# A change to a kernel

A Trainium2 kernel in raw Bass. Each change is traced through the code before it is run; then its result is given, and at the end why.

## The inputs

From the reference program:

~~~python
D_MODEL = 1024
BATCH = 1
SEQ = 256
DEPTH = 1
N_META = 16
EPS = 1e-6
MLA_HEADS = 8
Q_LORA = 384
KV_LORA = 256
QK_NOPE = 64
QK_ROPE = 32
V_DIM = 64
ROPE_BASE = 10000.0
Q_BLOCK = 128
LRU_WIDTH = D_MODEL
LRU_BLOCKS = 8
LRU_BW = LRU_WIDTH // LRU_BLOCKS
CONV_WIDTH = 4
LRU_C = 8.0
N_EXPERTS = 32
TOP_K = 4
D_FF = D_MODEL
SWIGLU_ALPHA = 1.702
SWIGLU_LIMIT = 7.0
EXPERT_BLOCK = 128
OFF_CQ = 0
OFF_CKV = OFF_CQ + Q_LORA
OFF_KR = OFF_CKV + KV_LORA
OFF_RX = OFF_KR + QK_ROPE
OFF_RG = OFF_RX + LRU_WIDTH
OFF_GATE = OFF_RG + LRU_WIDTH
D_IN = OFF_GATE + 2 * D_MODEL
kernel_name = 'hybrid_mla_rglru_moe_meta'
_drawn_inputs = setup_inputs
def setup_inputs(seed: int = 0) -> dict:
    key = jax.random.key(seed)
    ks = jax.random.split(key, 32)
    f32 = jnp.float32
    def nrm(k, shape, scale):
        return jax.random.normal(k, shape, f32) * scale
    def gain(k, shape):
        return 1.0 + 0.01 * jax.random.normal(k, shape, f32)
    L = DEPTH
    a0 = jax.random.uniform(ks[13], (L, LRU_WIDTH), f32, 0.9, 0.999)
    return {
        'x': nrm(ks[0], (BATCH, SEQ, D_MODEL), 1.0),
        'meta_tokens': nrm(ks[1], (N_META, D_MODEL), 1.0),
        'norm_mix_g': gain(ks[2], (L, D_MODEL)),
        'w_in': nrm(ks[3], (L, D_MODEL, D_IN), D_MODEL ** -0.5),
        'b_gate': nrm(ks[4], (L, 2 * D_MODEL), 0.02),
        'q_norm_g': gain(ks[5], (L, Q_LORA)),
        'w_uq': nrm(ks[6], (L, Q_LORA, MLA_HEADS * (QK_NOPE + QK_ROPE)), Q_LORA ** -0.5),
        'kv_norm_g': gain(ks[7], (L, KV_LORA)),
        'w_ukv': nrm(ks[8], (L, KV_LORA, MLA_HEADS * (QK_NOPE + V_DIM)), KV_LORA ** -0.5),
        'w_ao': nrm(ks[9], (L, MLA_HEADS * V_DIM, D_MODEL), (MLA_HEADS * V_DIM) ** -0.5),
        'conv_w': nrm(ks[10], (L, CONV_WIDTH, LRU_WIDTH), CONV_WIDTH ** -0.5),
        'conv_b': nrm(ks[11], (L, LRU_WIDTH), 0.02),
        'w_rg_a': nrm(ks[12], (L, LRU_BLOCKS, LRU_BW, LRU_BW), LRU_BW ** -0.5),
        'b_rg_a': nrm(ks[14], (L, LRU_WIDTH), 0.02),
        'w_rg_x': nrm(ks[15], (L, LRU_BLOCKS, LRU_BW, LRU_BW), LRU_BW ** -0.5),
        'b_rg_x': nrm(ks[16], (L, LRU_WIDTH), 0.02),
        'rg_lambda': jnp.log(a0) - jnp.log1p(-a0),
        'w_ro': nrm(ks[17], (L, LRU_WIDTH, D_MODEL), LRU_WIDTH ** -0.5),
        'w_out': nrm(ks[18], (L, D_MODEL, D_MODEL), D_MODEL ** -0.5),
        'norm_ffn_g': gain(ks[19], (L, D_MODEL)),
        'w_router': nrm(ks[20], (L, D_MODEL, N_EXPERTS), D_MODEL ** -0.5),
        'b_router': nrm(ks[21], (L, N_EXPERTS), 0.01),
        'w_up': nrm(ks[22], (L, N_EXPERTS, D_MODEL, 2 * D_FF), D_MODEL ** -0.5),
        'b_up': nrm(ks[23], (L, N_EXPERTS, 2 * D_FF), 0.02),
        'w_down': nrm(ks[24], (L, N_EXPERTS, D_FF, D_MODEL), D_FF ** -0.5),
        'b_down': nrm(ks[25], (L, N_EXPERTS, D_MODEL), 0.02),
        'norm_final_g': gain(ks[26], (D_MODEL,)),
    }
def setup_inputs(seed=0):
    import zlib
    import numpy as np
    out = dict(_drawn_inputs(seed))
    spreads = {}
    factors = {'b_gate': 3.245,
     'q_norm_g': 4.503,
     'kv_norm_g': 3.686,
     'b_rg_a': 33.802,
     'b_rg_x': 13.977,
     'b_up': 5.218,
     'b_down': 20.99,
     'norm_final_g': 176.431,
     'conv_b': 3.084,
     'norm_ffn_g': 3.097,
     'b_router': 4.33}
    for name, (base, spread) in spreads.items():
        noise = np.random.default_rng([zlib.crc32(name.encode()), seed]).standard_normal(out[name].shape)
        drawn = base * np.exp(spread * noise) if base else spread * noise
        out[name] = __import__('jax').numpy.asarray(drawn.astype(out[name].dtype))
    for name, factor in factors.items():
        out[name] = (out[name] * factor).astype(out[name].dtype)
    return out
~~~

## The kernel

This version passes the check below. Parts that the changes do not touch are left out, as marked.

~~~python
import math
from contextlib import ExitStack
import numpy as np
import concourse.bass as bass
from concourse import mybir
F32 = mybir.dt.float32
I32 = mybir.dt.int32
ALU = mybir.AluOpType
ACT = mybir.ActivationFunctionType
AX_X = mybir.AxisListType.X
P = 128
D = 1024
N_META = 16
SEQ = 256
T = SEQ + N_META
# ... lines 16 to 18 left out
NOPE, ROPE, VD = 64, 32, 64
QD = NOPE + ROPE
# ... lines 21 to 23 left out
E = 32
TOP_K = 4
F = 1024
# ... lines 27 to 33 left out
KT = D // P
QT = Q_LORA // P
KVT = KV_LORA // P
TT = SEQ // P
# ... lines 38 to 42 left out
CAP = 64
BLOCKS = SEQ // CAP
UNROLL = 4
GROUPS = E // UNROLL
# ... lines 47 to 49 left out
NCOL = E * BLOCKS + UNROLL
# ... lines 51 to 58 left out
CA = {}
_n = 0
for _name, _w in (("ident", 128), ("ones", 128), ("mask", 272), ("rot", 32), ("cos", T), ("sin", T)):
# ... lines 62 to 64 left out
CB = {}
_n = 0
for _name, _w in (("upper", 128), ("slot_id", 128), ("pick", NCOL), ("block_base", NCOL)):
    CB[_name] = (_n, _n + _w)
    _n += _w
NCB = _n
def constants():
    a = np.zeros((P, NCA), np.float32)
    a[:, slice(*CA["ident"])] = np.eye(P, dtype=np.float32)
    a[:, slice(*CA["ones"])] = 1.0
    q, k = np.arange(P)[:, None], np.arange(P)[None, :]
    a[:, CA["mask"][0] + 144:CA["mask"][1]] = np.where(k <= q, 0.0, MASKED)
    half = ROPE // 2
    rot = np.zeros((ROPE, ROPE), np.float32)
# ... lines 79 to 81 left out
    a[NOPE:QD, slice(*CA["rot"])] = rot
    inv = (np.float32(ROPE_BASE) ** (-np.arange(0, ROPE, 2, dtype=np.float32) / np.float32(ROPE))).astype(np.float32)
    ang = np.arange(T, dtype=np.float32)[:, None] * inv[None, :]
    a[NOPE:QD, slice(*CA["cos"])] = np.tile(np.cos(ang).astype(np.float32).T, (2, 1))
    a[NOPE:QD, slice(*CA["sin"])] = np.tile(np.sin(ang).astype(np.float32).T, (2, 1))
    b = np.zeros((P, NCB), np.float32)
# ... lines 88 to 94 stand in the diff
    loads = [("in", 0, 256), ("in", 256, 256), ("in", 512, 160), ("in", OFF_RX, 256), ("in", OFF_RG, 256),
             ("uq", 0, 384), ("uq", 384, 384), ("ukv", 0, 1024), ("gates", 0, 2)]
    for p in range(1, 4):
        loads += [("in", OFF_RX + 256 * p, 256), ("in", OFF_RG + 256 * p, 256), ("gates", 2 * p, 2)]
    for p in range(5):
# ... lines 100 to 107 left out
def layer(nc, x_in, meta_in, vec_in, ca_in, cb_in, w_in, w_uq, w_ukv, w_ao, w_rg_a, w_rg_x, w_ro, w_out,
          norm_ffn_g, w_router, b_router, w_exp, b_up, b_down, norm_final_g, out):
    with ExitStack() as ctx:
        def sb(name, shape, dt=F32):
            return ctx.enter_context(nc.sbuf_tensor(name, shape, dt))
        def sem(name):
            return ctx.enter_context(nc.semaphore(name))
        ring = sb("ring", [P, SLOTS, SLOT])
        X = sb("X", [P, TT, D])
# ... lines 117 to 121 left out
        ps = ctx.enter_context(nc.psum_tensor("ps", [P, 8, 512], F32))
        at = [0]
        def view(n, start=None):
            a = at[0] if start is None else start
            if start is None:
                at[0] += n
            assert a + n <= WORK, (a, n)
            return work[:, a:a + n]
        xnT = view(KT * T).rearrange("p (k t) -> p k t", k=KT)
        qh = view(HEADS * SEQ).rearrange("p (h t) -> p h t", h=HEADS)
# ... lines 132 to 134 left out
        cq = view(QT * SEQ).rearrange("p (k t) -> p k t", k=QT)
        ckv_at = at[0]
        ckv = view(KVT * T).rearrange("p (k t) -> p k t", k=KVT)
        oT = view(4 * SEQ).rearrange("p (k t) -> p k t", k=4)
# ... lines 139 to 145 left out
        xg = view(2 * SEQ).rearrange("p (k t) -> p k t", k=2)
        ug = view(2 * SEQ).rearrange("p (k t) -> p k t", k=2)
        gel_at = at[0]
        gel = view(KT * SEQ).rearrange("p (k t) -> p k t", k=KT)
        PT = view(2 * 384, cq_at).rearrange("p (b k q) -> p b k q", b=2, k=3)
        S = view(2 * T, ckv_at).rearrange("p (b t) -> p b t", b=2)
        xs = view(3 * D, rg_at).rearrange("p (k d) -> p k d", k=3)
        metab = view(D, rg_at + 3 * D)
        sqq = view(QT * SEQ, rg_at + 4 * D - 768).rearrange("p (k t) -> p k t", k=QT)
        sqk = view(KVT * T, cq_at + 1312).rearrange("p (k t) -> p k t", k=KVT)
        rq = view(SEQ, rg_at + 1100)
        rk = view(T, rg_at + 1100 + SEQ)
        ropeu = view(2 * SEQ, gel_at + 6 * SEQ).rearrange("p (k t) -> p k t", k=2)
        q_at = KT * T
        vec_rows = view(P, q_at)[0:NVEC, :]
        mT = view(KT * SEQ, rg_at).rearrange("p (k t) -> p k t", k=KT)
        ta = view(4 * SEQ, rg_at + 2 * (T + 3) + 10 * T).rearrange("p (k t) -> p k t", k=4)
        at[0] = 0
        xn2 = view(TT * D).rearrange("p (i d) -> p i d", i=TT)
        gfin = view(D)
        posm = view(TT * NCOL).rearrange("p (i n) -> p i n", i=TT)
        gate = view(TT * NCOL).rearrange("p (i n) -> p i n", i=TT)
        lg = view(TT * E).rearrange("p (i e) -> p i e", i=TT)
        selm = view(TT * E).rearrange("p (i e) -> p i e", i=TT)
        tmp = view(6 * E).rearrange("p (k e) -> p k e", k=6)
        assert at[0] <= q_at + HEADS * SEQ
        at[0] = q_at + HEADS * SEQ
        gffn = view(D)
# ... lines 174 to 188 stand in the diff
        act_h = view(512)
        actT = view(512).rearrange("p (j t) -> p j t", j=4)
        y = view(512)
        assert at[0] <= gel_at
        hT_at = gel_at
        hT = view(KT * SEQ, hT_at).rearrange("p (i k t) -> p i k t", i=TT, k=KT)
        sqx = xn2
        sqf = view(TT * D, hT_at).rearrange("p (i d) -> p i d", i=TT)
        flag_i = sb("flag_i", [1, 1], I32)
        ident = ca[:, slice(*CA["ident"])]
        ones = ca[:, slice(*CA["ones"])]
        maskc = ca[:, slice(*CA["mask"])]
        rotm = ca[NOPE:QD, slice(*CA["rot"])]
        cosT = ca[NOPE:QD, slice(*CA["cos"])]
        sinT = ca[NOPE:QD, slice(*CA["sin"])]
        upper = cb[:, slice(*CB["upper"])]
        slot_id = cb[:, slice(*CB["slot_id"])]
        pick_e = cb[:, slice(*CB["pick"])]
        block_base = cb[:, slice(*CB["block_base"])]
# ... lines 208 to 236 left out
        cmax = col(2)
# ... lines 238 to 240 left out
        slot_loaded = [sem(f"slot_loaded{s}") for s in range(SLOTS)]
        weights_used = sem("weights_used")
        const_in, ident_in, vec_in_s, x_in0, x_in1 = (
            sem(n) for n in ("const_in", "ident_in", "vec_in_s", "x_in0", "x_in1"))
        meta_in_s, moe_in, bdn_in, gfin_in = (
            sem(n) for n in ("meta_in_s", "moe_in", "bdn_in", "gfin_in"))
        dve_chain = sem("dve_chain")
        vecT_done, vec_read, vec_ready, softplus_in, sp_exp = (
            sem(n) for n in ("vecT_done", "vec_read", "vec_ready", "softplus_in", "sp_exp"))
        hc_ready, ssx_set, x0_sumsq, x0_var, x0_std = (
            sem(n) for n in ("hc_ready", "ssx_set", "x0_sumsq", "x0_var", "x0_std"))
        x0s_ready, x_sumsq, x_var, x_std, rsx_ready = (
            sem(n) for n in ("x0s_ready", "x_sumsq", "x_var", "x_std", "rsx_ready"))
        x1s_ready, ms_ready, xT_done, xT_read, xT_read_dve = (
            sem(n) for n in ("x1s_ready", "ms_ready", "xT_done", "xT_read", "xT_read_dve"))
        xs_read = sem("xs_read")
        proj_done, proj_read, lora_sq, lora_sum, lora_var = (
            sem(n) for n in ("proj_done", "proj_read", "lora_sq", "lora_sum", "lora_var"))
        lora_std, lora_ready, krot_done, qrot_done, rope_ready = (
            sem(n) for n in ("lora_std", "lora_ready", "krot_done", "qrot_done", "rope_ready"))
        scores_done, scores_read, rowmax_ready, exp_done, probs_ready = (
            sem(n) for n in ("scores_done", "scores_read", "rowmax_ready", "exp_done", "probs_ready"))
        probsT_done, probsT_ready, attn_done, attn_ready = (
            sem(n) for n in ("probsT_done", "probsT_ready", "attn_done", "attn_ready"))
        conv_ready, gelu_arg, gelu_tanh, gelu_free, lru_tanh = (
            sem(n) for n in ("conv_ready", "gelu_arg", "gelu_tanh", "gelu_free", "lru_tanh"))
        lru_arg, lru_sqrt, recurrence_done = (
            sem(n) for n in ("lru_arg", "lru_sqrt", "recurrence_done"))
        branch_done, branch_read, out_done, h_half, h_sumsq = (
            sem(n) for n in ("branch_done", "branch_read", "out_done", "h_half", "h_sumsq"))
        h_var, h_std, xn2_ready = (
            sem(n) for n in ("h_var", "h_std", "xn2_ready"))
        wr_ready, hT_done, hT_ready, hT_ready2, logits_done = (
            sem(n) for n in ("wr_ready", "hT_done", "hT_ready", "hT_ready2", "logits_done"))
        mask_ready, gexp_done, pos_done, pos_done_read, gate_ready = (
# ... lines 276 to 283 stand in the diff
            sem(n) for n in ("lin_ready", "act_ready", "actT_done", "actT_ready", "y_ready"))
        scat_done, scat_added = (
            sem(n) for n in ("scat_done", "scat_added"))
        last_scat, last_added, f_sumsq, f_var, f_std = (
            sem(n) for n in ("last_scat", "last_added", "f_sumsq", "f_var", "f_std"))
        fin_ready, out_stored = (
            sem(n) for n in ("fin_ready", "out_stored"))
# ... lines 291 to 306 left out
        hosts = hosts[2:] + [("gr", i) for i in range(KT)]
# ... lines 308 to 314 left out
        def _(spe):
            for k in range(3):
                src = x_in[0, P * k:P * k + P, :] if k < 2 else meta_in[:, :]
                if k < 2:
                    spe.dma_start(X[:, k, :], src).then_inc((x_in0, x_in1)[k], 16)
# ... lines 320 to 322 left out
            for n, (kind, a, w) in enumerate(LOADS):
# ... lines 324 to 326 left out
                if kind == "in":
                    parts = [(KT * w, kview[:, :, a:a + w], KT)]
                elif kind == "ro":
                    parts = [(KT * w, w_ro[0].rearrange("(k p) n -> p k n", p=P)[:, :, a:a + w], KT)]
# ... lines 331 to 346 left out
            def expert_loads(it, i):
                for u in range(UNROLL):
                    for c in range(UNITS_E):
                        m = u * PER_EXPERT + SPAN * c
                        s = (M0 + m) % SLOTS
                        spe.wait_ge(weights_used, it * (UNROLL * PER_EXPERT) + (M0 + m - SLOTS + SPAN))
                        spe.dma_start(ring[:, s:s + SPAN, :].rearrange("p s n -> p (s n)"), w_exp[i * UNROLL + u, c, :, :])\
                           .then_inc(slot_loaded[s], 16)
            with spe.Fori(0, GROUPS) as it:
                expert_loads(it, it)
# ... lines 357 to 362 left out
            for i in range(TT):
                spe.wait_ge(fin_ready, i + 1)
                spe.dma_start(out[0, P * i:P * i + P, :], X[:, i, :]).then_inc(out_stored, 16)
            spe.wait_ge(out_stored, 16 * TT)
        @block.gpsimd
        def _(pool):
            pool.wait_ge(attn_ready, NU)
            pool.dma_start(gffn, norm_ffn_g[0:1, :].broadcast_to([P, D])).then_inc(moe_in, 16)
# ... lines 371 to 377 stand in the diff
            pool.wait_ge(h_half, 2 * TT)
            pool.dma_start(gfin, norm_final_g.rearrange("(a d) -> a d", a=1).broadcast_to([P, D])).then_inc(gfin_in, 16)
        @block.tensor
        def _(pe):
# ... lines 382 to 406 left out
            def project(job, c, width, lo, hi, part=0, last=False):
# ... lines 408 to 410 left out
                wv = ring[:, slot_of(n), 0:KT * w].rearrange("p (k n) -> p k n", k=KT)
                for k in range(KT):
                    ins = nc.tensor.matmul(ps[part:part + width, b, 0:hi - lo], wv[:, k, o:o + width],
                                           xnT[:, k, lo:hi], start=(k == 0), stop=(k == KT - 1))
# ... lines 415 to 421 left out
            nc.tensor.transpose(ps[:, 7, 0:NVEC], vec_rows, ident[0:NVEC, 0:NVEC]).then_inc(vecT_done, 1)
            for t in range(3):
                pe.wait_ge((x0s_ready, x1s_ready, ms_ready)[t], 1)
                for i in range(KT):
                    c = slice(P * i, P * i + P)
                    if t == 0 and i == 7:
                        pe.wait_ge(vec_read, 1)
                    if t < 2:
                        nc.tensor.transpose(ps[:, i, N_META + P * t:N_META + P * t + P], xs[:, t, c], ident)
                    else:
                        nc.tensor.transpose(ps[:, i, 0:N_META], xs[0:N_META, 2, c], ident[0:N_META, 0:N_META])\
                          .then_inc(xT_done, 1)
            pe.wait_ge(xT_read, KT // 2)
            pe.wait_ge(xT_read_dve, KT // 2)
# ... lines 436 to 582 left out
            for g in range(2):
# ... lines 584 to 589 left out
                for i in range(4):
                    b = branch_begin()
                    for k in range(4):
                        ins = nc.tensor.matmul(ps[:, b, 0:SEQ], wv[:, k, P * i:P * i + P], oT[:, k, :],
# ... lines 594 to 598 left out
            def turn_h(i):
                for k in range(KT):
                    if k % 4 == 0:
                        pe.wait_ge(h_half, 2 * i + k // 4 + 1)
                    ins = nc.tensor.transpose(ps[:, 4 + 2 * i + k // 4, P * (k % 4):P * (k % 4) + P],
                                              X[:, i, P * k:P * k + P], ident)
                    if k % 4 == 3:
                        ins.then_inc(hT_done, 1)
            def router(i):
                pe.wait_ge(hT_ready, i + 1)
                for k in range(KT):
                    if k == 4:
                        pe.wait_ge(hT_ready2, i + 1)
                    ins = nc.tensor.matmul(ps[:, i, 0:E], hT[:, i, k, :], wr[:, k, :], start=(k == 0), stop=(k == KT - 1))
# ... lines 613 to 637 left out
            router(0)
            turn_h(1)
            router(1)
            pe.wait_ge(mask_ready, 1)
            nc.tensor.matmul(ps[:, 2, 0:E], upper, selm[:, 0, :], start=True, stop=True)
# ... lines 643 to 664 stand in the diff
                    ins = nc.tensor.matmul(ps[:, 6 + c, :], gpickT[CAP * c:CAP * c + CAP, (u + 1) % 2, i, :],
                                           y[CAP * c:CAP * c + CAP, :], start=True, stop=True)
# ... lines 667 to 682 stand in the diff
                    n = it * UNROLL + u
                    w0 = u * PER_EXPERT
                    def loaded(m):
                        s = (M0 + m) % SLOTS
# ... lines 687 to 726 stand in the diff
                        wv = ring[:, s + t % SPAN, :].rearrange("p (k n) -> p k n", k=2)
                        for k in range(2):
                            f = 2 * t + k
                            g, j = f // 4, f % 4
                            for c in range(2):
                                ins = nc.tensor.matmul(ps[CAP * c:CAP * c + CAP, 5, :], actT[:, j, CAP * g:CAP * g + CAP],
# ... lines 733 to 737 left out
            with pe.Fori(0, GROUPS) as it:
                experts(it)
            with pe.If(over > 0):
                with pe.Fori(1, BLOCKS) as j:
                    with pe.Fori(0, GROUPS) as i:
                        experts(j * GROUPS + i)
                pe.wait_ge(y_ready, BLOCKS * E + 1)
                pe.wait_ge(scat_added, TT * BLOCKS * E + 1)
            pe.wait_ge(y_ready, E + 1)
            pe.wait_ge(scat_added, TT * E + 1)
            for i in range(TT):
                for c in range(2):
                    nc.tensor.matmul(ps[:, (6 if i == 0 else 0) + c, :], gpickT[CAP * c:CAP * c + CAP, 1, i, :],
                                     y[CAP * c:CAP * c + CAP, :], start=True, stop=True).then_inc(last_scat, 1)
        @block.scalar
        def _(act):
            act.dma_start(vec_rows, vec_in[:, :]).then_inc(vec_in_s, 16)
            act.dma_start(ca[:, 0:P], ca_in[:, 0:P]).then_inc(ident_in, 16)
            act.dma_start(ca[:, P:], ca_in[:, P:]).then_inc(const_in, 16)
            act.wait_ge(ssx_set, 1)
            nc.scalar.activation(dummy, dummy, ACT.Sqrt)
            act.wait_ge(x_in0, 16)
            nc.scalar.activation(xs[:, 0, :], X[:, 0, :], ACT.Square, accum_out=ssx[:, 0:1]).then_inc(x0_sumsq, 1)
# ... lines 761 to 763 left out
            nc.scalar.activation(xs[:, 1, :], X[:, 1, :], ACT.Square, accum_out=ssx[:, 1:2]).then_inc(x_sumsq, 1)
# ... lines 765 to 772 left out
            nc.scalar.activation(xs[0:N_META, 2, :], metab[0:N_META, :], ACT.Copy, scale=rsx[0:N_META, 2:3])\
              .then_inc(ms_ready, 1)
            act.wait_ge(vec_ready, 1)
            for i in range(0, KT, 2):
                act.wait_ge(xT_done, i + 1)
                nc.scalar.activation(xnT[:, i, :], ps[:, i, 0:T], ACT.Copy, scale=v("norm_mix_g", i)).then_inc(xT_read, 1)
            act.wait_ge(softplus_in, 1)
            nc.scalar.activation(sp[:, 0:8], sp[:, 0:8], ACT.Exp, scale=-1.0).then_inc(sp_exp, 1)
            def read(job):
# ... lines 782 to 785 left out
                if kind == "cq":
                    ins = nc.scalar.activation(cq[:, i, :], ps[:, b, 0:SEQ], ACT.Copy)
                elif kind == "ckv":
                    ins = nc.scalar.activation(ckv[:, i, :], ps[:, b, 0:T], ACT.Copy)
                elif kind == "kr":
                    ins = nc.scalar.activation(kh[NOPE:QD, 0, :], ps[NOPE:QD, b, 0:T], ACT.Copy)
                elif kind == "rx":
# ... lines 793 to 796 left out
                    ins = nc.scalar.activation(rxp[:, i % 2, CONV - 1:], ps[:, b, 0:T], ACT.Copy)
                elif kind == "q":
                    ins = nc.scalar.activation(qh[0:QD, i, :], ps[0:QD, b, 0:SEQ], ACT.Copy)
                elif kind == "k":
                    nc.scalar.activation(kh[0:NOPE, 2 * i, :], ps[0:NOPE, b, 0:T], ACT.Copy)
                    ins = nc.scalar.activation(kh[0:NOPE, 2 * i + 1, :], ps[NOPE:P, b, 0:T], ACT.Copy)
                elif kind == "v":
                    m = min(P, T - P * i)
                    ins = nc.scalar.activation(vtok[0:m, i, :], ps[0:m, b, :], ACT.Copy)
                elif kind == "rg":
                    if i >= 2:
                        act.wait_ge(gelu_free, i // 2)
                    nc.scalar.activation(ug[:, i % 2, :], ps[:, b, 0:SEQ], ACT.Square)
                    ins = nc.scalar.activation(xg[:, i % 2, :], ps[:, b, 0:SEQ], ACT.Copy)
# ... lines 811 to 826 left out
            def attention_read(s):
                if 1 <= s <= NU:
# ... lines 829 to 832 left out
                    nc.scalar.activation(PT[:, r % 2, 0:full, :],
                                         ps[:, 6, 0:P * full].rearrange("p (k q) -> p k q", k=full), ACT.Copy)
                    t, m = kts[-1]
                    nc.scalar.activation(PT[0:m, r % 2, t, :], ps[0:m, 6, P * t:P * t + P], ACT.Copy)\
                      .then_inc(probsT_ready, 1)
                if s >= 2:
# ... lines 839 to 842 left out
                    nc.scalar.activation(oT[o:o + VD, h // 2, P * b:P * b + P], ps[o:o + VD, 6, 3 * P:4 * P], ACT.Copy)\
# ... lines 844 to 886 left out
            for i in range(TT):
                act.wait_ge(h_half, 2 * i + 2)
                if i == 0:
                    nc.scalar.activation(sqx[:, i, :], X[:, i, :], ACT.Square, accum_out=ss2[:, i:i + 1])\
                      .then_inc(h_sumsq, 1)
                act.wait_ge(hT_done, 2 * i + 1)
                nc.scalar.activation(hT[:, i, 0:4, :], ps[:, 4 + 2 * i, :].rearrange("p (k t) -> p k t", k=4),
                                     ACT.Copy).then_inc(hT_ready, 1)
                if i == 1:
                    nc.scalar.activation(sqx[:, i, :], X[:, i, :], ACT.Square, accum_out=ss2[:, i:i + 1])\
                      .then_inc(h_sumsq, 1)
                act.wait_ge(h_var, i + 1)
                nc.scalar.activation(rs2[:, i:i + 1], ss2[:, i:i + 1], ACT.Sqrt).then_inc(h_std, 1)
# ... lines 900 to 927 stand in the diff
                experts(it)
            act.wait_ge(flag_ready, 1)
            over = act.value_load(flag_i[0:1, 0:1], min_val=0, max_val=1)
            with act.If(over > 0):
# ... lines 932 to 935 left out
            for i in range(TT):
                for c in range(2):
                    act.wait_ge(last_added, 2 * i + c + 1)
                    nc.scalar.activation(sqf[:, i, 512 * c:512 * c + 512], X[:, i, 512 * c:512 * c + 512], ACT.Square,
# ... lines 940 to 943 left out
        def _(dve):
# ... lines 945 to 953 left out
            V.tensor_scalar(ssx[:, 0:1], ssx[:, 0:1], 1.0 / D, EPS, ALU.mult, ALU.add).then_inc(x0_var, 1)
# ... lines 955 to 958 left out
            V.tensor_scalar(xs[:, 0, :], X[:, 0, :], rsx[:, 0:1], None, ALU.mult).then_inc(x0s_ready, 1)
            dve.wait_ge(x_sumsq, 1)
            V.tensor_scalar(ssx[:, 1:2], ssx[:, 1:2], 1.0 / D, EPS, ALU.mult, ALU.add).then_inc(x_var, 1)
            dve.wait_ge(x_std, 1)
            link(V.reciprocal(rsx[:, 1:2], rsx[:, 1:2]))
            V.tensor_scalar(xs[:, 1, :], X[:, 1, :], rsx[:, 1:2], None, ALU.mult).then_inc(x1s_ready, 1)
            dve.wait_ge(x_sumsq, 2)
            V.tensor_scalar(ssx[:, 2:3], ssx[:, 2:3], 1.0 / D, EPS, ALU.mult, ALU.add).then_inc(x_var, 1)
# ... lines 967 to 973 left out
            for i in range(1, KT, 2):
# ... lines 975 to 979 left out
            link(V.tensor_scalar(sp[:, 16:24], sp[:, 0:8], 2.0, None, ALU.add))
# ... lines 981 to 983 left out
            link(V.tensor_scalar(sp[:, 24:32], sp[:, 0:8], 1.0 / 17, 1.0 / 15, ALU.mult, ALU.add))
            for d in (13, 11, 9, 7, 5, 3, 1):
                link(V.tensor_tensor(sp[:, 24:32], sp[:, 24:32], sp[:, 0:8], ALU.mult))
                link(V.tensor_scalar(sp[:, 24:32], sp[:, 24:32], 1.0 / d, None, ALU.add))
            link(V.tensor_tensor(sp[:, 24:32], sp[:, 24:32], sp[:, 16:24], ALU.mult))
            link(V.tensor_scalar(sp[:, 8:16], sp[:, 8:16], 0.0, None, ALU.max))
            link(V.scalar_tensor_tensor(out=sp[:, 24:32], in0=sp[:, 24:32], scalar=2.0, in1=sp[:, 8:16],
                                        op0=ALU.mult, op1=ALU.add))
# ... lines 992 to 994 left out
            dve.wait_ge(xT_done, KT)
# ... lines 996 to 1016 left out
            V.tensor_scalar(rq, ps[:, 4, 0:SEQ], 1.0 / Q_LORA, EPS, ALU.mult, ALU.add).then_inc(lora_var, 1)
            V.tensor_scalar(rk, ps[:, 5, 0:T], 1.0 / KV_LORA, EPS, ALU.mult, ALU.add).then_inc(lora_var, 1)
# ... lines 1019 to 1056 left out
            def gelu_end(p):
                dve.wait_ge(gelu_tanh, p + 1)
                V.scalar_tensor_tensor(out=gel[:, 2 * p:2 * p + 2, :], in0=ug, scalar=1.0, in1=xg,
                                       op0=ALU.add, op1=ALU.mult).then_inc(gelu_free, 1)
            def recur_arg(p):
# ... lines 1062 to 1064 left out
                V.scalar_tensor_tensor(out=th, in0=tr, scalar=1.0, in1=th, op0=ALU.add, op1=ALU.mult).then_inc(lru_arg, 1)
            def recur(p):
# ... lines 1067 to 1069 left out
                V.tensor_tensor_scan(tr[:, 0, :], av[:, 0, :], ti[:, 0, :], 0.0, ALU.mult, ALU.add)
                link(V.tensor_tensor_scan(tr[:, 1, :], av[:, 1, :], ti[:, 1, :], 0.0, ALU.mult, ALU.add))
# ... lines 1072 to 1074 left out
            def softmax_in(s):
# ... lines 1076 to 1081 left out
                ins = V.scalar_tensor_tensor(out=S[:, k, 0:w], in0=ps[:, 4 + k, 0:w], scalar=SCALE,
                                             in1=maskc[:, T - w:T], op0=ALU.mult, op1=ALU.add)
                ins.then_inc(scores_read, 1)
                dve.wait_ge(scores_read, s + 1)
                link(V.tensor_reduce(mx[:, k:k + 1], S[:, k, 0:w], AX_X, ALU.max))
# ... lines 1087 to 1098 left out
            def merge_rec(i):
                dve.wait_ge(proj_read, JOB[("gr", i)] + 1)
                dve.wait_ge(branch_done, i + 1)
                V.scalar_tensor_tensor(out=mT[:, i, :], in0=ta[:, i % 4, :], scalar=1.0, in1=ps[:, (3, 7)[i % 2], 0:SEQ],
                                       op0=ALU.add, op1=ALU.mult).then_inc(branch_read, 1)
            def merge_attn(i):
                dve.wait_ge(proj_read, JOB[("ga", i)] + 1)
                dve.wait_ge(branch_done, KT + i + 1)
                link(V.scalar_tensor_tensor(out=ta[:, i % 4, :], in0=ta[:, i % 4, :], scalar=1.0,
                                            in1=ps[:, (3, 7)[i % 2], 0:SEQ], op0=ALU.add, op1=ALU.mult))
                V.tensor_tensor(mT[:, i, :], mT[:, i, :], ta[:, i % 4, :], ALU.add).then_inc(branch_read, 1)
# ... lines 1110 to 1128 left out
                if kind == "gr" and i % 2 == 1 and i > 1:
                    merge_rec(i - 3)
                    merge_rec(i - 2)
            merge_rec(KT - 2)
            merge_rec(KT - 1)
# ... lines 1134 to 1147 stand in the diff
                dve.wait_ge(logits_done, i + 1)
                link(V.scalar_tensor_tensor(out=lg[:, i, :], in0=ps[:, i, 0:E], scalar=rs2[:, i:i + 1], in1=brt,
                                            op0=ALU.mult, op1=ALU.add))
                return V.max(t8[:, i, :], lg[:, i, :])
            def normed(i):
                V.scalar_tensor_tensor(out=xn2[:, i, :], in0=X[:, i, :], scalar=rs2[:, i:i + 1], in1=gffn,
                                       op0=ALU.mult, op1=ALU.mult).then_inc(xn2_ready, 1)
            for i in range(TT):
# ... lines 1156 to 1158 left out
                    dve.wait_ge(weights_used, M0)
                for c in range(2):
                    xi = X[:, i, 512 * c:512 * c + 512]
                    ins = V.scalar_tensor_tensor(out=xi, in0=ps[:, 2 * i + c, :], scalar=0.5, in1=xi,
                                                 op0=ALU.mult, op1=ALU.add)
# ... lines 1164 to 1170 stand in the diff
                    dve.wait_ge(h_sumsq, i + 1)
                    V.tensor_scalar(ss2[:, i:i + 1], ss2[:, i:i + 1], 1.0 / D, EPS, ALU.mult, ALU.add).then_inc(h_var, 1)
                dve.wait_ge(hT_done, 2 * i + 2)
                V.tensor_copy(hT[:, i, 4:8, :], ps[:, 5 + 2 * i, :].rearrange("p (k t) -> p k t", k=4))\
                 .then_inc(hT_ready2, 1)
                if i == 1:
                    logits(0)
                    dve.wait_ge(h_sumsq, i + 1)
                    V.tensor_scalar(ss2[:, i:i + 1], ss2[:, i:i + 1], 1.0 / D, EPS, ALU.mult, ALU.add).then_inc(h_var, 1)
# ... lines 1180 to 1186 left out
            k4 = t8[:, :, TOP_K - 1:TOP_K].broadcast_to([P, TT, E])
            gt, eq, rank = (tmp[:, 2 * q:2 * q + 2, :] for q in range(3))
            V.tensor_tensor(eq, lg, k4, ALU.is_equal)
            link(V.tensor_tensor(gt, lg, k4, ALU.is_gt))
            link(V.tensor_reduce(ngt, gt, AX_X, ALU.add))
            for i in range(TT):
                ins = V.tensor_tensor_scan(rank[:, i, :], ones[:, 0:E], eq[:, i, :], ngt[:, i:i + 1], ALU.mult, ALU.add)
            link(ins)
            link(V.scalar_tensor_tensor(out=eq, in0=rank, scalar=TOP_K + 0.5, in1=eq, op0=ALU.is_lt, op1=ALU.mult))
            V.tensor_tensor(selm, gt, eq, ALU.add).then_inc(mask_ready, 1)
            normed(1)
            dve.wait_ge(mask_ready, 1)
            dve.wait_ge(pos_done, 1)
            link(V.scalar_tensor_tensor(out=rank, in0=ps[:, 2, 0:TT * E].rearrange("p (i e) -> p i e", i=TT), scalar=1.0,
                                        in1=selm, op0=ALU.add, op1=ALU.mult))
            for j in range(BLOCKS + 1):
                w = min(E, NCOL - E * j)
                bb = block_base[:, E * j:E * j + w].rearrange("p (a n) -> p a n", a=1).broadcast_to([P, TT, w])
                ins = V.scalar_tensor_tensor(out=posm[:, :, E * j:E * j + w], in0=rank[:, :, 0:w], scalar=-1.0,
                                             in1=bb, op0=ALU.add, op1=ALU.subtract)
                if j == 0:
                    link(ins)
                    pick_tokens(0)
            dve.wait_ge(gexp_done, TT)
            link(V.tensor_tensor(lg, lg, selm, ALU.mult))
            link(V.tensor_reduce(esum, lg, AX_X, ALU.add))
            link(V.reciprocal(esum, esum))
            for i in range(TT):
                for j in range(BLOCKS + 1):
                    w = min(E, NCOL - E * j)
                    ins = V.tensor_scalar(gate[:, i, E * j:E * j + w], lg[:, i, 0:w], esum[:, i:i + 1], None, ALU.mult)
            ins.then_inc(gate_ready, 1)
# ... lines 1219 to 1253 stand in the diff
            over = dve.value_load(flag_i[0:1, 0:1], min_val=0, max_val=1)
            with dve.If(over > 0):
                with dve.Fori(1, BLOCKS) as j:
                    with dve.Fori(0, GROUPS) as i:
                        experts(j * GROUPS + i)
            def add_last(i, c):
                dve.wait_ge(last_scat, 2 * i + c + 1)
                xi = X[:, i, 512 * c:512 * c + 512]
                V.tensor_tensor(xi, ps[:, (6 if i == 0 else 0) + c, :], xi, ALU.add).then_inc(last_added, 1)
            def final_var(i):
                dve.wait_ge(f_sumsq, 2 * i + 2)
                link(V.tensor_tensor(ssf[:, i:i + 1], ssh[:, 2 * i:2 * i + 1], ssh[:, 2 * i + 1:2 * i + 2], ALU.add))
                V.tensor_scalar(ssf[:, i:i + 1], ssf[:, i:i + 1], 1.0 / D, EPS, ALU.mult, ALU.add).then_inc(f_var, 1)
            def final_norm(i):
                dve.wait_ge(f_std, i + 1)
                link(V.reciprocal(rsf[:, i:i + 1], rsf[:, i:i + 1]))
                V.scalar_tensor_tensor(out=X[:, i, :], in0=X[:, i, :], scalar=rsf[:, i:i + 1], in1=gfin,
# ... lines 1271 to 1280 left out
_INS = ["x", "meta_tokens", "vec", "ca", "cb", "w_in", "w_uq", "w_ukv", "w_ao", "w_rg_a", "w_rg_x", "w_ro", "w_out",
        "norm_ffn_g", "w_router", "b_router", "w_exp", "b_up", "b_down", "norm_final_g"]
def kernel(**inputs):
    import concourse.bacc as _bacc
    from concourse.bass_utils import run_bass_kernel_spmd as _run
    arrays = {k: np.ascontiguousarray(np.asarray(a)) for k, a in inputs.items()}
    arrays["vec"] = np.concatenate([arrays[name].reshape(rows, P) for name, rows in VEC_ROWS], axis=0)
    arrays["ca"], arrays["cb"] = constants()
    up = arrays.pop("w_up")[0].reshape(E, KT // SPAN, SPAN, P, 2 * F).transpose(0, 1, 3, 2, 4)
    down = arrays.pop("w_down")[0].reshape(E, 4 // SPAN, 2 * SPAN, P, D).transpose(0, 1, 3, 2, 4)
    arrays["w_exp"] = np.concatenate([up.reshape(E, KT // SPAN, P, SPAN * SLOT), down.reshape(E, 4 // SPAN, P, SPAN * SLOT)],
# ... lines 1292 to 1298 left out
    args.append(nc.dram_tensor("out_0_dram", (1, SEQ, D), F32, kind="ExternalOutput").ap())
# ... lines 1300 to 1302 left out
~~~

## The check

Each version is built for the chip and then run in the instruction-level simulator with its race detector on. The run must end, and the outputs must be finite and agree with the reference within bounds. A version can fail by a data race, a semaphore race, a deadlock, NaN or inf, wrong values, a read of memory that it has not written, or a refusal by the build. The simulator fills memory that was never written with NaN and refuses most reads of bytes that still belong to an earlier tile.

## Change 1, to the kernel above

~~~diff
--- before.py
+++ after.py
@@ -88,7 +88,7 @@
     b[:, slice(*CB["upper"])] = np.triu(np.ones((P, P), np.float32), 1)
     b[:, slice(*CB["slot_id"])] = np.arange(P) % CAP
     n = np.arange(NCOL)
-    b[:E, slice(*CB["pick"])] = (n[None, :] % E == np.arange(E)[:, None])
+    b[:2 * E, slice(*CB["pick"])] = (n[None, :] % E == np.arange(2 * E)[:, None] % E)
     b[:, slice(*CB["block_base"])] = CAP * (n // E)
     return a, b
 def mixer_loads():
@@ -174,15 +174,14 @@
         wr = view(KT * E).rearrange("p (k e) -> p k e", k=KT)
         brt = view(E)
         cb = view(NCB)
-        bup = view(2 * F)
+        bup = view(F)
+        xeT = view(2 * KT * P).rearrange("p (b k t) -> p b k t", b=2, k=KT)
         assert at[0] <= ckv_at + KVT * T
         at[0] = ckv_at + KVT * T
         sel = view(2 * CAP).rearrange("p (b t) -> p b t", b=2)
-        pick = view(TT * CAP).rearrange("p (i t) -> p i t", i=TT)
+        pick = view(TT * P).rearrange("p (i u t) -> p i u t", i=TT, u=2)
         gpick = view(TT * P).rearrange("p (i t) -> p i t", i=TT)
         gpickT = view(2 * TT * P).rearrange("p (b i t) -> p b i t", b=2, i=TT)
-        xe = view(512)
-        xeT = view(512).rearrange("p (j t) -> p j t", j=4)
         hg = view(512)
         hl = view(512)
         sg = view(512)
@@ -276,8 +275,8 @@
             sem(n) for n in ("mask_ready", "gexp_done", "pos_done", "pos_done_read", "gate_ready"))
         gateT_done, flag_ready, pick_ready, route_ready = (
             sem(n) for n in ("gateT_done", "flag_ready", "pick_ready", "route_ready"))
-        y_zeroed, gather_done, xe_ready, xeT_done, xeT_ready = (
-            sem(n) for n in ("y_zeroed", "gather_done", "xe_ready", "xeT_done", "xeT_ready"))
+        y_zeroed, gather_done, xeT_ready = (
+            sem(n) for n in ("y_zeroed", "gather_done", "xeT_ready"))
         gpickT_done, gpickT_ready, hidden_read, glu_ready, sig_done = (
             sem(n) for n in ("gpickT_done", "gpickT_ready", "hidden_read", "glu_ready", "sig_done"))
         lin_ready, act_ready, actT_done, actT_ready, y_ready = (
@@ -371,7 +370,8 @@
             pool.dma_start(wr, w_router[0].rearrange("(k p) e -> p k e", p=P)).then_inc(moe_in, 16)
             pool.dma_start(brt, b_router[0:1, :].broadcast_to([P, E])).then_inc(moe_in, 16)
             pool.dma_start(cb, cb_in[:, :]).then_inc(moe_in, 16)
-            pool.dma_start(bup[0:E, :], b_up[0]).then_inc(moe_in, 16)
+            for b in range(2):
+                pool.dma_start(bup[E * b:E * b + E, :], b_up[0, :, F * b:F * b + F]).then_inc(moe_in, 16)
             pool.wait_ge(y_zeroed, 1)
             for c in range(2):
                 pool.dma_start(y[CAP * c:CAP * c + E, :], b_down[0, :, 512 * c:512 * c + 512]).then_inc(bdn_in, 16)
@@ -643,22 +643,23 @@
             nc.tensor.matmul(ps[:, 2, E:2 * E], ones, selm[:, 0, :], start=True, stop=False, skip_group_check=True)
             nc.tensor.matmul(ps[:, 2, E:2 * E], upper, selm[:, 1, :], start=False, stop=True, skip_group_check=True)\
               .then_inc(pos_done, 1)
-            nc.tensor.matmul(ps[:, 3, 0:E], ones, selm[:, 0, :], start=True, stop=False)
-            nc.tensor.matmul(ps[:, 3, 0:E], ones, selm[:, 1, :], start=False, stop=True).then_inc(pos_done, 1)
-            def gather():
-                for c in range(2):
+            nc.tensor.matmul(ps[:, 1, 64:64 + E], ones, selm[:, 0, :], start=True, stop=False)
+            nc.tensor.matmul(ps[:, 1, 64:64 + E], ones, selm[:, 1, :], start=False, stop=True).then_inc(pos_done, 1)
+            def gather(h):
+                for j in range(4):
                     for i in range(TT):
-                        ins = nc.tensor.matmul(ps[CAP * c:CAP * c + CAP, 2, :], pick[:, i, :],
-                                               xn2[:, i, 512 * c:512 * c + 512], start=(i == 0), stop=(i == TT - 1))
+                        ins = nc.tensor.matmul(ps[:, 2 + h, P * j:P * j + P], xn2[:, i, P * (4 * h + j):P * (4 * h + j) + P],
+                                               pick[:, i, :, :], start=(i == 0), stop=(i == TT - 1))
                 ins.then_inc(gather_done, 1)
-            def turn_route():
+            def turn_route(bank, o):
                 for i in range(TT):
-                    ins = nc.tensor.transpose(ps[:, 5, P * i:P * i + P], gpick[:, i, :], ident)
+                    ins = nc.tensor.transpose(ps[:, bank, o + P * i:o + P * i + P], gpick[:, i, :], ident)
                 ins.then_inc(gpickT_done, 1)
-            def turn_gathered():
-                for j in range(4):
-                    ins = nc.tensor.transpose(ps[:, 3, P * j:P * j + P], xe[:, P * j:P * j + P], ident)
-                ins.then_inc(xeT_done, 1)
+            def up_bias(par):
+                for q in range(4):
+                    c, b = q % 2, q // 2
+                    nc.tensor.matmul(ps[CAP * c:CAP * c + CAP, b, :], sel[E * b:E * b + E, par, :],
+                                     bup[E * b:E * b + E, 512 * c:512 * c + 512], start=True, stop=False)
             def scatter(u, i, it):
                 pe.wait_ge(scat_added, (it * UNROLL + u) * TT + (i + 1))
                 for c in range(2):
@@ -667,16 +668,16 @@
                 ins.then_inc(scat_done, 1)
             pe.wait_ge(xn2_ready, TT)
             pe.wait_ge(pick_ready, 1)
-            gather()
+            gather(0)
+            gather(1)
             pe.wait_ge(gate_ready, 1)
             for i in range(TT):
                 ins = nc.tensor.transpose(ps[:, 4, P * i:P * i + P], gate[:, i, 0:P], ident)
             ins.then_inc(gateT_done, 1)
-            pe.wait_ge(xe_ready, 1)
+            pe.wait_ge(route_ready, 1)
+            turn_route(4, SEQ)
             pe.wait_ge(pos_done_read, 1)
-            turn_gathered()
-            pe.wait_ge(route_ready, 1)
-            turn_route()
+            up_bias(0)
             pe.wait_ge(bdn_in, 32)
             def experts(it):
                 for u in range(UNROLL):
@@ -687,40 +688,35 @@
                         before = sum(32 if LOADS[q][0] == "gates" else 16 for q in range(s, M0, SLOTS))
                         pe.wait_ge(slot_loaded[s], it * (16 * UNROLL * PER_EXPERT // SLOTS) + (before + 16 * (m // SLOTS + 1)))
                         return s
-                    pe.wait_ge(hidden_read, n + 1)
-                    for q in range(4):
-                        c, b = q % 2, q // 2
-                        nc.tensor.matmul(ps[CAP * c:CAP * c + CAP, b, :], sel[0:E, u % 2, :],
-                                         bup[0:E, 512 * q:512 * q + 512], start=True, stop=False)
-                    pe.wait_ge(xeT_ready, n + 1)
                     for k in range(KT):
+                        if u % 2 == 0 and k % 4 == 0:
+                            pe.wait_ge(xeT_ready, n + (k // 4 + 1))
                         if k % SPAN == 0:
                             s = loaded(w0 + k)
-                        g, j = k // 4, k % 4
                         for q in range(4):
                             c, b = q % 2, q // 2
-                            ins = nc.tensor.matmul(ps[CAP * c:CAP * c + CAP, b, :], xeT[:, j, CAP * g:CAP * g + CAP],
+                            ins = nc.tensor.matmul(ps[CAP * c:CAP * c + CAP, b, :], xeT[:, u // 2, k, CAP * (u % 2):CAP * (u % 2) + CAP],
                                                    ring[:, s + k % SPAN, 512 * q:512 * q + 512], start=False, stop=(k == KT - 1))
                         if k % SPAN == SPAN - 1:
                             ins.then_inc(weights_used, SPAN)
                         if k == 1:
                             pe.wait_ge(y_ready, n + 1)
                             scatter(u, 0, it)
-                        if k == 4:
-                            scatter(u, 1, it)
+                    if u % 2 == 0:
+                        pe.wait_ge(pick_ready, it * (UNROLL // 2) + (u // 2 + 2))
+                    pe.wait_ge(gpickT_ready, n + 1)
+                    gather(u % 2)
                     pe.wait_ge(route_ready, n + 2)
-                    pe.wait_ge(xe_ready, n + 1)
-                    gather()
-                    pe.wait_ge(gpickT_ready, n + 1)
-                    turn_route()
+                    pe.wait_ge(hidden_read, n + 1)
+                    up_bias((u + 1) % 2)
                     pe.wait_ge(act_ready, n + 1)
                     for j in range(4):
                         ins = nc.tensor.transpose(ps[:, 4, P * j:P * j + P], act_h[:, P * j:P * j + P], ident)
                     ins.then_inc(actT_done, 1)
-                    pe.wait_ge(xe_ready, n + 2)
-                    turn_gathered()
+                    scatter(u, 1, it)
+                    pe.wait_ge(xeT_ready, n + 2)
+                    turn_route(3 - u % 2, 0)
                     pe.wait_ge(actT_ready, n + 1)
-                    pe.wait_ge(gpickT_ready, n + 2)
                     for t in range(4):
                         if t % SPAN == 0:
                             s = loaded(w0 + KT + t)
@@ -900,28 +896,32 @@
             act.wait_ge(mask_ready, 1)
             for i in range(TT):
                 nc.scalar.activation(lg[:, i, :], lg[:, i, :], ACT.Exp, bias=nm1[:, i:i + 1]).then_inc(gexp_done, 1)
-            act.wait_ge(gather_done, 1)
-            nc.scalar.activation(xe, ps[:, 2, :], ACT.Copy).then_inc(xe_ready, 1)
+            for h in range(2):
+                act.wait_ge(gather_done, h + 1)
+                nc.scalar.activation(xeT[:, 0, 4 * h:4 * h + 4, :], ps[:, 2 + h, :].rearrange("p (j t) -> p j t", j=4),
+                                     ACT.Copy).then_inc(xeT_ready, 1)
             act.wait_ge(gateT_done, 1)
             nc.scalar.activation(gpickT[:, 1, :, :], ps[:, 4, 0:SEQ].rearrange("p (i t) -> p i t", i=TT),
                                  ACT.Copy).then_inc(y_ready, 1)
             act.wait_ge(gpickT_done, 1)
-            nc.scalar.activation(gpickT[:, 0, :, :], ps[:, 5, 0:SEQ].rearrange("p (i t) -> p i t", i=TT),
+            nc.scalar.activation(gpickT[:, 0, :, :], ps[:, 4, SEQ:2 * SEQ].rearrange("p (i t) -> p i t", i=TT),
                                  ACT.Copy).then_inc(gpickT_ready, 1)
             def experts(it):
                 for u in range(UNROLL):
                     n = it * UNROLL + u
+                    h = u % 2
                     act.wait_ge(glu_ready, n + 1)
                     nc.scalar.activation(sg, hg, ACT.Sigmoid, scale=ALPHA).then_inc(sig_done, 1)
-                    act.wait_ge(gather_done, n + 2)
-                    act.wait_ge(xeT_done, n + 1)
-                    nc.scalar.activation(xe, ps[:, 2, :], ACT.Copy).then_inc(xe_ready, 1)
-                    act.wait_ge(gpickT_done, n + 2)
-                    nc.scalar.activation(gpickT[:, (u + 1) % 2, :, :], ps[:, 5, 0:SEQ].rearrange("p (i t) -> p i t", i=TT),
-                                         ACT.Copy).then_inc(gpickT_ready, 1)
+                    act.wait_ge(gather_done, n + 3)
+                    nc.scalar.activation(xeT[:, 1 - u // 2, 4 * h:4 * h + 4, :],
+                                         ps[:, 2 + h, :].rearrange("p (j t) -> p j t", j=4), ACT.Copy).then_inc(xeT_ready, 1)
                     act.wait_ge(actT_done, n + 1)
                     nc.scalar.activation(actT, ps[:, 4, :].rearrange("p (j t) -> p j t", j=4), ACT.Copy)\
                       .then_inc(actT_ready, 1)
+                    act.wait_ge(gpickT_done, n + 2)
+                    nc.scalar.activation(gpickT[:, (u + 1) % 2, :, :],
+                                         ps[:, 3 - h, 0:SEQ].rearrange("p (i t) -> p i t", i=TT),
+                                         ACT.Copy).then_inc(gpickT_ready, 1)
                     act.wait_ge(weights_used, n * PER_EXPERT + (M0 + PER_EXPERT))
                     nc.scalar.activation(y, ps[:, 5, :], ACT.Copy).then_inc(y_ready, 1)
             with act.Fori(0, GROUPS) as it:
@@ -1134,14 +1134,14 @@
             for i in range(KT):
                 merge_attn(i)
             def pick_tokens(n):
-                for i in range(TT):
-                    ins = V.tensor_scalar(pick[:, i, :], slot_id[:, 0:CAP], posm[:, i, bass.ds(n, 1)], None, ALU.is_equal)
-                ins.then_inc(pick_ready, 1)
+                at_slot = slot_id.rearrange("p (i u t) -> p i u t", i=1, u=2).broadcast_to([P, TT, 2, CAP])
+                wanted = posm[:, :, bass.ds(n, 2)].rearrange("p i (u t) -> p i u t", t=1).broadcast_to([P, TT, 2, CAP])
+                V.tensor_tensor(pick, at_slot, wanted, ALU.is_equal).then_inc(pick_ready, 1)
             def route(n, par):
                 for i in range(TT):
                     V.tensor_scalar(gpick[:, i, :], slot_id, posm[:, i, bass.ds(n, 1)], gate[:, i, bass.ds(n, 1)],
                                     ALU.is_equal, ALU.mult)
-                V.tensor_scalar(sel[0:E, par, :], ones[0:E, 0:CAP], pick_e[0:E, bass.ds(n, 1)], None, ALU.mult)\
+                V.tensor_scalar(sel[0:2 * E, par, :], ones[0:2 * E, 0:CAP], pick_e[0:2 * E, bass.ds(n, 1)], None, ALU.mult)\
                  .then_inc(route_ready, 1)
             t8 = top8.rearrange("p (i k) -> p i k", i=TT)
             def logits(i):
@@ -1164,7 +1164,7 @@
                     ins.then_inc(h_half, 1)
                 if i == 0:
                     V.memset(y, 0.0).then_inc(y_zeroed, 1)
-                    dve.wait_ge(moe_in, 16 * 5)
+                    dve.wait_ge(moe_in, 16 * 6)
                     g8 = vec[:, VEC_AT["norm_ffn_g"]:VEC_AT["norm_ffn_g"] + KT].rearrange("p (k a) -> p k a", a=1)
                     V.tensor_tensor(wr, wr, g8.broadcast_to([P, KT, E]), ALU.mult).then_inc(wr_ready, 1)
                 if i == 0:
@@ -1219,35 +1219,34 @@
             dve.wait_ge(gate_ready, 1)
             route(0, 0)
             dve.wait_ge(pos_done, 2)
-            V.tensor_reduce(cmax[:, 0:1], ps[:, 3, 0:E], AX_X, ALU.max).then_inc(pos_done_read, 1)
+            V.tensor_reduce(cmax[:, 0:1], ps[:, 1, 64:64 + E], AX_X, ALU.max).then_inc(pos_done_read, 1)
             dve.wait_ge(pos_done_read, 1)
             link(V.tensor_scalar(cmax[:, 1:2], cmax[:, 0:1], CAP + 0.5, None, ALU.is_gt))
             V.tensor_copy(flag_i[0:1, 0:1], cmax[0:1, 1:2]).then_inc(flag_ready, 1)
-            dve.sem_inc(hidden_read, 1)
             dve.sem_inc(scat_added, 1)
-            dve.wait_ge(xeT_done, 1)
-            V.tensor_copy(xeT, ps[:, 3, :].rearrange("p (j t) -> p j t", j=4)).then_inc(xeT_ready, 1)
+            def add_scattered(n, i):
+                dve.wait_ge(scat_done, n * TT + (i + 1))
+                xi = X[:, i, :].rearrange("p (c n) -> p c n", c=2)
+                V.tensor_tensor(xi, ps[:, 6:8, :], xi, ALU.add).then_inc(scat_added, 1)
             def experts(it):
                 for u in range(UNROLL):
                     n = it * UNROLL + u
+                    if u % 2 == 0:
+                        dve.wait_ge(gather_done, n + 2)
+                        pick_tokens(n + 2)
                     dve.wait_ge(gpickT_done, n + 1)
-                    pick_tokens(n + 1)
                     route(n + 1, (u + 1) % 2)
-                    for i in range(TT):
-                        dve.wait_ge(scat_done, n * TT + (i + 1))
-                        xi = X[:, i, :].rearrange("p (c n) -> p c n", c=2)
-                        V.tensor_tensor(xi, ps[:, 6:8, :], xi, ALU.add).then_inc(scat_added, 1)
+                    add_scattered(n, 0)
                     dve.wait_ge(weights_used, n * PER_EXPERT + (M0 + KT))
                     V.tensor_scalar(hg, ps[:, 0, :], LIMIT, None, ALU.min).then_inc(glu_ready, 1)
                     V.tensor_scalar(hl, ps[:, 1, :], LIMIT, -LIMIT, ALU.min, ALU.max).then_inc(hidden_read, 1)
-                    dve.wait_ge(hidden_read, n + 2)
+                    dve.wait_ge(hidden_read, n + 1)
                     V.scalar_tensor_tensor(out=hl, in0=hl, scalar=1.0, in1=hg, op0=ALU.add, op1=ALU.mult)\
                      .then_inc(lin_ready, 1)
                     dve.wait_ge(lin_ready, n + 1)
                     dve.wait_ge(sig_done, n + 1)
                     V.tensor_tensor(act_h, hl, sg, ALU.mult).then_inc(act_ready, 1)
-                    dve.wait_ge(xeT_done, n + 2)
-                    V.tensor_copy(xeT, ps[:, 3, :].rearrange("p (j t) -> p j t", j=4)).then_inc(xeT_ready, 1)
+                    add_scattered(n, 1)
             with dve.Fori(0, GROUPS) as it:
                 experts(it)
             dve.wait_ge(flag_ready, 1)
~~~

### Trace

1. The hunks, in order.
- `pick` constant: rows 0..63, one-hot on `n % E`, repeated.
- Views: `bup` [64,1024]; `xeT` [P,2,8,128], moved below `ckv_at + KVT*T`; `pick` [P,2,2,64]; `xe` gone.
- `xe_ready` and `xeT_done` removed.
- Pool: two `bup` loads; `moe_in` target 96.
- PE: counts to `ps[:,1,64:96]`; `gather(h)` to bank 2+h; `turn_route(bank,o)`; `up_bias(par)`; loop reordered.
- ACT: copies banks 2/3 to `xeT`; `gpickT` read from bank 4 or 3-h.
- DVE: `pick_tokens` for two experts; `sel` 64 rows; `cmax` from bank 1; `add_scattered` split; the initial `hidden_read` increment dropped.

2. Space and `moe_in`. The first region loses 1024 floats of `bup` and gains 2048 of `xeT`. The limit of its assert depends on lines left out. The new `xeT` lies over the old tail of `bup` and 1024 floats beyond; its first write follows `gather_done` 1, hence `xn2_ready`, after the mixer. DMAs on `moe_in`: gffn, wr, brt, cb, bup twice, 6×16 = 96, as in `16 * 6`.

3. Semaphore totals after trip n. `gather_done`: 2 from the prologue, n+3 after trip n. `xeT_ready` runs likewise. `pick_ready`: 1, plus one per even trip; trip 0 waits 2, trip 2 waits 3, trip 4 waits 2+2 = 4. `hidden_read`: n+1 from `hl` of trip n, the value both PE and DVE wait on. `gpickT_done` and `gpickT_ready`: n+2 after trip n. `scat_added`: 1+2(n+1); `scatter(u,0)` needs 2n+1, `scatter(u,1)` needs 2n+2. Trip 31 ends at 65 = `TT * E + 1`.

4. Is there a cycle? Trip 0 on DVE: `gather_done` 2 (prologue), pick, `gpickT_done` 1, route, `scat_done` 1 (PE at k=1), `weights_used` M0+8, hg, hl, `sig_done` 1, act_h, `scat_done` 2. On PE: `gather(0)` needs pick 2 and `gpickT_ready` 1; `up_bias` needs route 2 and hidden 1; transposes need `act_ready` 1; `scatter(0,1)` needs `scat_added` 2, given earlier; `xeT_ready` 2 is from the prologue. Trip 1: DVE waits `gpickT_done` 2, given by PE's trip 0 `turn_route`. PE's `xeT_ready` 3 comes from ACT's trip 1-earlier copy, that is trip 0's, after `gather_done` 3. Trip 2 needs `xeT_ready` 3 and 4, from ACT trips 0 and 1. No wait depends on a later instruction of its own chain.

5. `pick` and `xeT` buffers. `pick_tokens(n+2)` waits `gather_done` n+2, the `gather(1)` of trip n-1, the last reader of the old pair. Trips 0,1 read `xeT[:,0]` and ACT fills `xeT[:,1]`; trips 2,3 reverse this. ACT's trip 2 write to buffer 0 follows `gather_done` 5, behind trip 1's matmuls; the tensor engine page of the Trainium skill states that matmuls start and end in program order. Last trip: `ds(32,2)`, or `ds(128,2)` at n = 126, stays below NCOL = 132.

6. Banks 2 and 3 in the loop. Trip n: `gather` writes bank 2+h, `turn_route` writes 3-h. Trip 0's `turn_route` to bank 3 waits `xeT_ready` 2, the prologue read of bank 3. Trip 1's `gather(1)` to bank 3 waits `gpickT_ready` 2, ACT's read of it. Trip 1's `turn_route` to bank 2 waits `xeT_ready` 3, ACT's trip 0 read. Trip 2's `gather(0)` waits `gpickT_ready` 3. The alternation is closed by those two waits. Within `gather`, each j group finishes its two matmuls before the next `start`.

7. Banks 5, 6, 7, `y`, `gpickT`. The down projection to bank 5 follows `y_ready` n+1. ACT rewrites `y` after `weights_used` of the down matmuls, which follow `scatter(u,1)`. ACT writes `gpickT[(u+1)%2]` after `gpickT_done` n+2, issued after both scatters that read that half. `scatter(u,0)` waits for the previous trip's second add. Bank 4 transposes follow PE's `actT_ready` wait of the trip before; on trip 0 `gpickT_ready` 1 covers the prologue reads.

8. `gpick` and `sel`. `route(n+1)` waits `gpickT_done` n+1, so the earlier `turn_route` is complete; that instruction also follows the `up_bias` that read the same `sel` parity. PE's `route_ready` n+2 precedes both readers. The increment sits on the `sel` instruction behind the `gpick` writes in the strict FIFO vector queue.

9. `up_bias`. Rows 32..63 of `sel` and `bup` (b=1) write bank 1, rows 0..31 write bank 0: different row tiles, different banks. Both operands start at partition 32b. `bup[32:64]` holds columns 1024..2047, the old q = 2,3. In the loop it waits `hidden_read` n+1, after hg and hl have read banks 0 and 1. In the prologue it waits `pos_done_read` 1, after `cmax` read bank 1. The next up matmuls have `start=False` and add onto the bias, with no other `start` on banks 0/1 between.

10. Count matmuls in bank 1. `router(1)` writes `ps[:,1,0:32]`, which `logits(1)` reads. The new matmuls follow `mask_ready` 1, which follows `selm`, built from `lg` through linked DVE steps. The `logits(1)` call is in lines left out; `selm` needs both tiles, so the read precedes.

11. Prologue `gather(0)` into bank 2. DVE reads `ps[:,2,0:64]` for `rank`, linked, then `pick_tokens(0)`; PE waits `pick_ready` 1. Bank 3 was last read in the `h_half` stage, before the second half of `turn_h(1)`, which waits `h_half` 4. Both are ordered.

12. Prologue bank 4. PE writes `ps[:,4,0:256]` with the gate transposes and increments `gateT_done`. ACT then runs `wait_ge(gateT_done, 1)` and reads `ps[:, 4, 0:SEQ]`, incrementing `y_ready`. PE next runs `wait_ge(route_ready, 1)` and `turn_route(4, SEQ)`, writing `ps[:,4,256:512]` on all 128 partitions. Does anything put ACT's read before that write? `route_ready` 1 comes from DVE's `route(0, 0)`, which waits only on `gate_ready` 1; DVE's last wait on ACT is `gexp_done`, before the read. PE's first wait on `y_ready` is at k=1 of trip 0, after `turn_route`. Nor is the read held until the write ends: ACT waits `gpickT_done` 1 only after it. The old code sent this transpose to bank 5. The columns are disjoint, but the PSUM page of the Trainium skill states that two engines on one bank and quadrant at once collide even at different addresses, and that PSUM is to be guarded by bank. The gap is short: `route(0,0)` is three small instructions released by the same `gate_ready` as the gate transposes, while ACT's copy of 256 columns starts after them. The two accesses are unordered in both directions.

13. Remaining operands. `pick[:, i, :, :]` as moving operand is contiguous, 128 columns. The `tensor_tensor` in `pick_tokens` has partition plus three free dims, both inputs starting at partition 0, one with a register offset in the loop; the Trainium skill does not say whether that layout is refused. Tail matmuls use `gpickT[...,1,...]`, written in trip 30 for expert 31; those of tile 1 use banks 0/1, after the stray last `up_bias`.

14. Weighing. The loop counts close for trips 0, 1, 2 and 31, with no deadlock and no stale buffer. The space assert and the broadcast operand stay open but show no fault in the printed lines. One fault is present on every schedule: PE's `turn_route(4, SEQ)` and ACT's read of `ps[:, 4, 0:SEQ]` share bank 4 with no semaphore between them. It occurs in the prologue, before the expert loop. The expected first failure is a PSUM bank conflict reported as a data race.

Verdict before the run: it fails with a data race (chance of passing: 17 in 100).

### Result

The version failed with a data race.

~~~text
PsumBankConflict: PSUM bank conflict (core 0): Activation READ(ps) and the earlier PE WRITE(ps) both use PSUM bank 4, partitions 0-31, and nothing orders them: the earlier instruction is PE instruction #682 and engine Activation is only synchronized with PE instructions through #680.
Prior Instruction I-1516 :  PE Matmult out=[dt.float32@ps_set+2432:[[4096, 128], [1, 128]]] in=[dt.float32@ca_set:[[1104, 128], [1, 128]], dt.float32@work_set+9760:[[16800, 128], [1, 128]]] start_tensor_calc=True stop_tensor_calc=True is_transpose=True tile_size=(128, 128) tile_position=(0, 0)  update:S[gpickT_done]++1
Current Instruction I-2760 : ACT Activation wait:S[gateT_done]>=1 out=[dt.float32@work_set+10144:[[16800, 128], [1, 256]]] in=[dt.float32@ps_set+2048:[[4096, 128], [1, 256]], 0, 1, 0] func=ActivationFunctionType.Copy  update:S[y_ready]++1
~~~

## Why change 1 failed

Another version passed the same check. Against the failing version:

~~~diff
--- before.py
+++ after.py
@@ -675,7 +675,7 @@
                 ins = nc.tensor.transpose(ps[:, 4, P * i:P * i + P], gate[:, i, 0:P], ident)
             ins.then_inc(gateT_done, 1)
             pe.wait_ge(route_ready, 1)
-            turn_route(4, SEQ)
+            turn_route(5, 0)
             pe.wait_ge(pos_done_read, 1)
             up_bias(0)
             pe.wait_ge(bdn_in, 32)
@@ -743,7 +743,7 @@
             pe.wait_ge(scat_added, TT * E + 1)
             for i in range(TT):
                 for c in range(2):
-                    nc.tensor.matmul(ps[:, (6 if i == 0 else 0) + c, :], gpickT[CAP * c:CAP * c + CAP, 1, i, :],
+                    nc.tensor.matmul(ps[:, (6 if i == 0 else 4) + c, :], gpickT[CAP * c:CAP * c + CAP, 1, i, :],
                                      y[CAP * c:CAP * c + CAP, :], start=True, stop=True).then_inc(last_scat, 1)
         @block.scalar
         def _(act):
@@ -904,7 +904,7 @@
             nc.scalar.activation(gpickT[:, 1, :, :], ps[:, 4, 0:SEQ].rearrange("p (i t) -> p i t", i=TT),
                                  ACT.Copy).then_inc(y_ready, 1)
             act.wait_ge(gpickT_done, 1)
-            nc.scalar.activation(gpickT[:, 0, :, :], ps[:, 4, SEQ:2 * SEQ].rearrange("p (i t) -> p i t", i=TT),
+            nc.scalar.activation(gpickT[:, 0, :, :], ps[:, 5, 0:SEQ].rearrange("p (i t) -> p i t", i=TT),
                                  ACT.Copy).then_inc(gpickT_ready, 1)
             def experts(it):
                 for u in range(UNROLL):
@@ -1258,7 +1258,7 @@
             def add_last(i, c):
                 dve.wait_ge(last_scat, 2 * i + c + 1)
                 xi = X[:, i, 512 * c:512 * c + 512]
-                V.tensor_tensor(xi, ps[:, (6 if i == 0 else 0) + c, :], xi, ALU.add).then_inc(last_added, 1)
+                V.tensor_tensor(xi, ps[:, (6 if i == 0 else 4) + c, :], xi, ALU.add).then_inc(last_added, 1)
             def final_var(i):
                 dve.wait_ge(f_sumsq, 2 * i + 2)
                 link(V.tensor_tensor(ssf[:, i:i + 1], ssh[:, 2 * i:2 * i + 1], ssh[:, 2 * i + 1:2 * i + 2], ALU.add))
~~~

The prologue call `turn_route(4, SEQ)` puts the `gpick` transposes in PSUM bank 4, where ACT is still due to read the gate transposes. With 512 floats a bank, I-1516's offset 2432 is 4×512+384, the second transpose of `turn_route`. I-2760's offset 2048 with 256 columns is `ps[:, 4, 0:SEQ]`.

ACT waits only for `gateT_done` 1, which covers PE through #680. PE waits only for `route_ready` 1, which DVE raises after `gate_ready`. The read's own signal, `y_ready`, is first awaited by PE at `k == 1` of trip 0, after `turn_route`.

The columns are disjoint, but the deciding rule is by bank. The PSUM page cited in step 12 states that two engines on one bank and quadrant at once collide even at different addresses, and the message applies that rule. The kernel before the change sent these transposes to bank 5.

The repair `turn_route(5, 0)`, with ACT reading `ps[:, 5, 0:SEQ]`, removes this conflict. The passing version also moves the tail matmuls of tile 1 and their `add_last` reads from banks 0 and 1 to banks 4 and 5. Those lines run after the expert loop and play no part in the message; no run shows whether they are needed. Bank 5's earlier DVE read signals `hT_ready2` 1, which `router(0)` awaits. ACT's read follows `gpickT_done` 1, and trip 0's down projection follows `gpickT_ready` 1.

By that page a chip raises `PSUM_COLLISION` and can return wrong data where the two accesses overlap in time; this was not run.

The trace in hindsight. The forecast was right, and by the real cause. Step 12 decided it: it named `turn_route(4, SEQ)` and ACT's read of `ps[:, 4, 0:SEQ]`, the pair in the message, and showed no semaphore in either direction.



Step 2 left the space assert open on left-out lines, and step 13 left the broadcast operand of `pick_tokens` open; the build accepted both. Step 10 rested on the left-out `logits(1)` call, inferring its order from `selm`. The failing run stopped in the prologue, so it did not test steps 3 to 8; the passing version keeps those loop lines and ran them in the simulator only. The trace named no second fault. Step 13 let the tail matmuls into banks 0 and 1 stand after the stray last `up_bias`; the failing run stopped before them and the passing version moved them, so that point is untested.

To carry over. When a change moves a matmul or transpose output into unused columns of a PSUM bank that another engine reads, look for a semaphore that orders that read against the new write. Disjoint columns of one bank and quadrant do not separate two engines.
